# A change to a kernel

A Trainium2 kernel in Tile for eight cores. Each change is traced through the code before it is run; then its result is given, and at the end why.

## The inputs

From the reference program:

~~~python
D_MODEL = 1024
BATCH = 1
SEQ = 512
DEPTH = 1
MLA_HEADS = 8
MLA_Q_LORA = 256
MLA_KV_LORA = 256
MLA_NOPE = 64
MLA_ROPE = 32
MLA_V = 64
ROPE_THETA = 10000.0
DIL_PAIRS = ((128, 1), (512, 4), (2048, 16))
DIL_GROUPS = 3
DIL_HEADS_PER_GROUP = 4
DIL_HEAD_DIM = 128
DIL_HEADS = DIL_GROUPS * DIL_HEADS_PER_GROUP
MEM_LEN = 256
MEM_HEADS = 4
MEM_HEAD_DIM = 128
D_FF = 2816
N_BRANCHES = 3
Q_BLOCK = 128
EPS = 1e-5
ALPHA = (2 * DEPTH) ** 0.25
BETA = (8 * DEPTH) ** -0.25
MLA_OUT = MLA_HEADS * MLA_V
DIL_OUT = DIL_HEADS_PER_GROUP * DIL_HEAD_DIM
DIL_QKV = 3 * DIL_HEADS * DIL_HEAD_DIM
MEM_OUT = MEM_HEADS * MEM_HEAD_DIM
GATE_COLS = N_BRANCHES * D_MODEL
IN_SPLITS = (MLA_Q_LORA, MLA_KV_LORA, MLA_ROPE, DIL_QKV, MEM_OUT, GATE_COLS)
IN_COLS = MLA_Q_LORA + MLA_KV_LORA + MLA_ROPE + DIL_QKV + MEM_OUT + GATE_COLS
kernel_name = "hybrid_gated_mla_dilated_mem_encoder"
_first_inputs = setup_float32
_narrow_inputs = setup_float32
~~~

The reference program's inputs, by name, type and shape, before any split over the cores:

~~~text
x: bfloat16 [1, 512, 1024]
mem: bfloat16 [1, 256, 1024]
w_in: bfloat16 [1, 1024, 8736]
mla_q_norm: bfloat16 [1, 256]
mla_kv_norm: bfloat16 [1, 256]
w_uq: bfloat16 [1, 256, 768]
w_ukv: bfloat16 [1, 256, 1024]
w_mem_kv: bfloat16 [1, 1024, 1024]
w_br_mla: bfloat16 [1, 512, 1024]
w_br_dil: bfloat16 [1, 512, 1024]
w_br_mem: bfloat16 [1, 512, 1024]
w_o: bfloat16 [1, 1024, 1024]
ffn1_w_gate: bfloat16 [1, 1024, 2816]
ffn1_w_up: bfloat16 [1, 1024, 2816]
ffn1_w_down: bfloat16 [1, 2816, 1024]
ffn2_w_gate: bfloat16 [1, 1024, 2816]
ffn2_w_up: bfloat16 [1, 1024, 2816]
ffn2_w_down: bfloat16 [1, 2816, 1024]
ln1_g: bfloat16 [1, 1024]
ln1_b: bfloat16 [1, 1024]
ln2_g: bfloat16 [1, 1024]
ln2_b: bfloat16 [1, 1024]
ln3_g: bfloat16 [1, 1024]
ln3_b: bfloat16 [1, 1024]
~~~

## The kernel

This version passes the check below. Parts that the changes do not touch are left out, as marked.

~~~python
import contextlib
import numpy as np
import ml_dtypes
import concourse.bass as bass
from concourse import mybir
BF = mybir.dt.bfloat16
F32 = mybir.dt.float32
I32 = mybir.dt.int32
AF = mybir.ActivationFunctionType
OP = mybir.AluOpType
AX = mybir.AxisListType
GROUPS = [list(range(8))]
ALPHA = 2.0 ** 0.25
# ... lines 14 to 59 left out
def kernel(tc, ins, outs):
    nc = tc.nc
    V, S, G, PE, SP = nc.vector, nc.scalar, nc.gpsimd, nc.tensor, nc.sync
# ... lines 63 to 74 left out
    with contextlib.ExitStack() as es:
        W = es.enter_context(tc.sbuf_pool(name="wts", bufs=1))
        A = es.enter_context(tc.sbuf_pool(name="acts", bufs=1))
        T = es.enter_context(tc.sbuf_pool(name="tmp", bufs=2))
        P = es.enter_context(tc.psum_pool(name="ps", bufs=1))
        es.enter_context(tc.manual_schedule())
        def mmp(shape=(128, 512), dt=F32, name="mm"):
            return P.tile(list(shape), dt, name=name, tag="mm", bufs=4)
        def accp(shape=(128, 512), dt=F32, name="acc"):
            return P.tile(list(shape), dt, name=name, tag="acc", bufs=2)
        def tpp(shape=(128, 1024), dt=BF, name="tp"):
            return P.tile(list(shape), dt, name=name, tag="tp", bufs=1)
        def stp(shape=(128, 512), dt=F32, name="st"):
            return P.tile(list(shape), dt, name=name, tag="st", bufs=1)
        def mm(o, lhsT, rhs, start, stop, **k):
            return PE.matmul(o, lhsT=lhsT, rhs=rhs, start=start, stop=stop, **k)
        def evac(eng, o, i, scale=None):
            if eng == "V":
                if scale is None:
                    return V.tensor_copy(o, i)
                return V.tensor_scalar(out=o, in0=i, scalar1=scale, scalar2=None, op0=OP.mult)
            if scale is None:
                return S.copy(o, i)
            return S.activation(o, i, AF.Copy, scale=scale)
        wsrc = W.tile([128, 512], BF, name="wsrc")
        V.memset(wsrc[:], 1.0)
        epst = W.tile([128, 1], F32, name="epst")
        V.memset(epst[:], EPS)
        def preload(func):
            d = T.tile([128, 1], F32, name="preload")
            S.activation(d[:], epst[:], func)
        def warm(n, cols=512):
            ps = mmp(name="warm")
            for i in range(n):
                mm(ps[:, :cols], wsrc[:, 0:128], wsrc[:, :cols], True, True)
        hold = []
        def load(o, i, **k):
            d = SP.dma_start(out=o, in_=i, **k)
            while hold:
                tc.add_manual_dep(d.ins, hold.pop().ins.name, SYNC)
            return d
        kp = "(k p) f -> p k f"
        x_nat = W.tile([128, 4, 1024], BF, name="x_nat", tag="xw")
        xv = ins["x"][0].rearrange("(t p) d -> p t d", p=128)
        wg1 = W.tile([128, 8, 352], BF, name="wg1", tag="wg")
# ... lines 120 to 127 stand in the diff
        load(x_nat[:, 2:4, :], xv[:, 2:4, :])
        pid = SP.partition_id()
        head = pid // 2
        half = pid % 2
        pid_v = V.partition_id()
        half_v = pid_v % 2
        srcs_v = (pid_v // 2) % 2
        def load_down(i):
            wd = W.tile([128, 3, 1024], BF, name=f"wd{i}", tag="wd")
            src = ins[f"ffn{i}_w_down"][0]
            load(wd[:, 0:2, :], src[0:256, :].rearrange("(m p) d -> p m d", p=128))
            load(wd[0:96, 2, :], src[256:352, :])
            return wd
        wd1 = load_down(1)
        load(cst[:, 1:4, :], consts_d[:, 1:4, :])
        xo_nat = A.tile([64, 1024], BF, name="xo_nat")
        load(xo_nat[:], ins["x"][0].rearrange("(j r) d -> r j d", r=8)[bass.ds(pid, 1), :, :])
        eyea = W.tile([128, 128], F32, name="eyea")
        load(eyea[:], eyea_d[:])
        lnt = W.tile([128, 6, 8], BF, name="lnt")
        ln_nat = W.tile([48, 128], BF, name="ln_nat")
        for i in range(3):
            for k, nm in enumerate("gb"):
                load(ln_nat[16 * i + 8 * k:16 * i + 8 * k + 8, :], ins[f"ln{i + 1}_{nm}"][0].rearrange("(k p) -> k p", k=8))
        win = ins["w_in"][0].rearrange("(k p) c -> p k c", k=8)
        wdil = W.tile([128, 8, 9, 128], BF, name="wdil", tag="dw")
        dilv = win[:, :, 544:5152].rearrange("p k (g h c) -> p k g h c", g=9, h=4)
# ... lines 155 to 167 stand in the diff
        g_all = A.tile([128, 8, 3, 2, 32], BF, name="g_all")
        m_in = A.tile([128, 8, 64], BF, name="m_in")
# ... lines 170 to 179 stand in the diff
            inc = cc.remote_dma_broadcast_einops(o, i, remote_sem=sem, **kw)
            cc.wait_inc(sem, inc, acquire=[o if acquire is None else acquire])
        xT = W.tile([128, 8, 2, 8, 32], BF, name="xT", tag="xtw")
        def transpose_x(t):
            for h in range(2):
                tp = P.tile([128, 4, 16, 8], BF, name="tpx", tag="mm", bufs=4)
                for d in range(4):
# ... lines 187 to 198 stand in the diff
                        for dt in range(d0, d0 + 4):
# ... lines 200 to 208 stand in the diff
                k = 128 if m < 2 else 96
                ps = f.ps[m]
# ... lines 211 to 255 stand in the diff
                V.tensor_tensor(out=t1[:], in0=f.y, in1=bc(mu), op=OP.subtract)
                V.tensor_tensor(out=t1[:], in0=t1[:], in1=gb(0), op=OP.mult)
                V.reciprocal(rstd[:], rstd[:])
                V.tensor_tensor(out=t1[:], in0=t1[:], in1=bc(rstd[:]), op=OP.mult)
                r = V.tensor_tensor(out=outv, in0=t1[:], in1=gb(1), op=OP.add)
                f.t1, f.b = t1, gb(1)
# ... lines 262 to 274 stand in the diff
        transpose_x(2)
        transpose_x(3)
        rsA = fA.down("VSVS")
        tp = tpp((128, 8, 64))
        for dt in range(8):
            PE.transpose(tp[:, dt, :], xo_nat[:, 128 * dt:128 * dt + 128], ident[0:64, 0:64])
        V.tensor_copy(xoT[:], tp[:])
# ... lines 282 to 309 stand in the diff
        load(wc[:, 4:8, 0:544], win[:, 4:8, 0:544])
        cng = W.tile([128, 4], BF, name="cng")
        load(cng[:, 0:2], ins["mla_q_norm"][0].rearrange("(k p) -> p k", p=128), allow_slow_non_contiguous=True)
        load(cng[:, 2:4], ins["mla_kv_norm"][0].rearrange("(k p) -> p k", p=128), allow_slow_non_contiguous=True)
        kcs = W.tile([128, 64], F32, name="kcs")
# ... lines 315 to 323 stand in the diff
        v0 = A.tile([128, 4, 128], BF, name="v0")
        v12 = A.tile([128, 2, 2, 128], BF, name="v12")
        def select(hf):
            hv = h1all[:, hf].rearrange("p (u s b) d j -> p u s b d j", u=2, s=2)
            for u in range(2):
                V.tensor_copy(h1sel[:, :, :, hf, u, :], hv[:, u, bass.ds(half_v, 1), :, :, :].rearrange("p s b d j -> p (s b) d j"))
        def proj_kv0(hf, eng):
            pk = mmp((128, 2, 256))
            for k in range(2):
                for dt in range(8):
                    mm(pk[:, k, :], wdil[:, dt, 3 + 3 * k, :], h1all[:, hf, :, dt, :], dt == 0, dt == 7)
            evac(eng, kv0T[:, :, hf, :], pk[:])
        def proj_q(hf, pq, q):
            for dt in range(8):
                mm(pq[:, q, :], wdil[:, dt, q, :] if q < 3 else wmq[:, dt, :], h1sel[:, :, dt, hf].rearrange("p b u j -> p b (u j)"), dt == 0, dt == 7)
        def evac_q(hf, pq, eng):
            evac(eng, qT[:, :, :, hf].rearrange("p q b u j -> p q b (u j)"), pq[:].rearrange("p q (b f) -> p q b f", b=2), scale=128.0 ** -0.5)
        def proj_k(hf, eng):
            pk = mmp((128, 2, 128))
            for g in range(2):
                for dt in range(8):
                    mm(pk[:, g, :], wdil[:, dt, 4 + g, :], h1sel[:, :, dt, hf].rearrange("p b u j -> p b (u j)"), dt == 0, dt == 7)
            evac(eng, kT[:, :, :, hf].rearrange("p q b u j -> p q b (u j)"), pk[:].rearrange("p q (b f) -> p q b f", b=2))
        def proj_gate(hf, b):
            pg = mmp((128, 8, 32))
            for dt in range(8):
                mm(pg[:], wgt[:, dt, 128 * b:128 * b + 128], h1all[:, hf, :, dt, :], dt == 0, dt == 7)
# ... lines 351 to 357 stand in the diff
        proj_q(0, pq, 1)
        lnB.stats()
        h1B = lnB.finish(h1own[:, 1])
        proj_q(0, pq, 2)
        proj_q(0, pq, 3)
# ... lines 363 to 369 stand in the diff
        pc = stp((128, 5, 64))
        for t in range(5):
            k = 128 if t < 4 else 64
            o = pc[:, t, :] if t < 4 else pc[64:128, t, :]
            for dt in range(8):
                mm(o, wc[:, dt, 128 * t:128 * t + k], h1own[:, :, dt, :], dt == 0, dt == 7)
        c32 = A.tile([128, 4, 64], F32, name="c32")
        csq = A.tile([128, 4, 64], BF, name="csq")
        S.activation(csq[:], pc[:, 0:4, :], AF.Square)
        kt = A.tile([128, 64], F32, name="kt")
        V.tensor_tensor(out=kt[64:128, :], in0=pc[64:128, 4, :], in1=kcs[64:128, :], op=OP.mult)
        V.tensor_tensor(out=c32[:], in0=pc[:, 0:4, :], in1=cng[:].unsqueeze(2).to_broadcast([128, 4, 64]), op=OP.mult)
        ga = [proj_gate(0, 0)]
        pst = stp((128, 3, 64))
        for q in range(2):
            for t in range(2):
                mm(pst[:, q, :], ones_c, csq[:, 2 * q + t, :], t == 0, t == 1)
        mm(pst[64:128, 2, :], lm[64:128, :], kt[64:128, :], True, True)
        crs = A.tile([128, 128], F32, name="crs")
        S.activation(crs[:].rearrange("p (q j) -> p q j", q=2), pst[:, 0:2, :], AF.Sqrt, bias=epst[:])
        S.copy(c_own[64:128, 4, :], pst[64:128, 2, :])
        V.reciprocal(crs[:], crs[:])
        for q in range(2):
            cd = V.tensor_tensor(out=c_own[:, 2 * q:2 * q + 2, :], in0=c32[:, 2 * q:2 * q + 2, :],
                                 in1=crs[:, 64 * q:64 * q + 64].unsqueeze(1).to_broadcast([128, 2, 64]), op=OP.mult)
        xchg(c_all[:], c_own[:], repeat="R p t j -> S p R t j")
        hold.append(h1B)
        wuq = W.tile([128, 2, 128], BF, name="wuq")
        load(wuq[:, :, 0:96], ins["w_uq"][0].rearrange("(k p) c -> p k c", p=128))
        wukv = W.tile([128, 2, 128], BF, name="wukv")
# ... lines 400 to 423 stand in the diff
            g()
        select(1)
        proj_kv0(1, "S")
        pq = mmp((128, 4, 128))
        for q in range(4):
            proj_q(1, pq, q)
        evac_q(1, pq, "V")
        proj_k(1, "V")
        tp = tpp((128, 4, 128))
        for k in range(4):
            PE.transpose(tp[:, k, :], kv0T[:, 1, k // 2, 128 * (k % 2):128 * (k % 2) + 128], ident)
        evac("V", v0[:], tp[:])
        G.tensor_copy(wuq[:, :, 96:112], wuq[:, :, 80:96])
        G.tensor_copy(wuq[:, :, 112:128], wuq[:, :, 64:80])
        qx = A.tile([128, 512], F32, name="qx")
        kx = A.tile([128, 512], F32, name="kx")
        vx = A.tile([128, 4, 2, 64], BF, name="vx")
        ps = mmp()
        for k in range(2):
            mm(ps[:], wuq[:, k, :], c_all[:, :, k, :], k == 0, k == 1)
        V.tensor_tensor(out=qx[:], in0=ps[:], in1=tqs[:], op=OP.mult)
        ps = mmp()
        for k in range(2):
            mm(ps[0:64, :], wukv[:, k, 0:64], c_all[:, :, 2 + k, :], k == 0, k == 1)
        S.copy(kx[0:64, :], ps[0:64, :])
        V.tensor_copy(kx[64:128, :].rearrange("p (r j) -> p r j", r=8), c_all[64:128, :, 4, :])
        ps = mmp((128, 4, 64))
        for t in range(4):
            for e in range(2):
                for k in range(2):
                    mm(ps[64 * e:64 * e + 64, t, :], c_all[:, 2 * t + e, 2 + k, :], wukv[:, k, 64:128], k == 0, k == 1)
        V.tensor_copy(vx[:, :, 0, :], ps[:])
        S.copy(vx[:, :, 1, :], ps[:])
# ... lines 457 to 463 stand in the diff
            def s1(f):
                f.ps = mmp()
                mm(f.ps[:], qx[:, 128 * f.t:128 * f.t + 128], kx[:], True, True)
            def s2(f):
                nm = T.tile([128, 1], F32, name="nm")
                V.tensor_reduce(out=nm[:], in_=f.ps[:], axis=AX.X, op=OP.max, negate=True)
                f.pr = T.tile([128, 512], BF, name="pr", bufs=3)
                f.den = T.tile([128, 1], F32, name="den", bufs=3)
                S.activation(f.pr[:], f.ps[:], AF.Exp, bias=nm[:], accum_out=f.den[:])
            def s4(f):
                rd = T.tile([128, 1], F32, name="rd")
                V.reciprocal(rd[:], f.den[:])
                V.tensor_scalar(out=f.pr[:], in0=f.pr[:], scalar1=rd[:], scalar2=None, op0=OP.mult)
            def s5(f):
                tp = tpx((128, 4, 128))
                for k in range(4):
                    PE.transpose(tp[:, k, :], f.pr[:, 128 * k:128 * k + 128], ident)
                f.pT = T.tile([128, 4, 128], BF, name="pT")
                evac("S", f.pT[:], tp[:])
            def s7(f):
# ... lines 484 to 491 stand in the diff
                f.b = b
            def s1(f):
                b = f.b
                f.ps0, f.ps1 = mmp(), mmp()
                q = lambda g: qT[:, g, b].rearrange("p h u j -> p (h u j)")
                mm(f.ps0[:], q(0), kv0T[:, 0].rearrange("p h f -> p (h f)"), True, True)
                for g in range(2):
                    mm(f.ps1[:, 128 * g:128 * g + 128], q(1 + g), kT[:, g, b].rearrange("p h u j -> p (h u j)"), True, True)
                mm(f.ps1[:, 256:512], q(3), kmT[:], True, True)
            def s2(f):
                b = f.b
                sb = T.tile([128, 768], F32, name="sb", bufs=1)
                mx = T.tile([128, 4], F32, name="mx")
                nx = T.tile([128, 2], F32, name="nx")
                V.tensor_tensor_reduce(out=sb[:, 0:512], in0=f.ps0[:], in1=bias[:, b, 0:512], scale=1.0, scalar=-3.0e38, op0=OP.add, op1=OP.max, accum_out=mx[:, 0:1])
                V.tensor_tensor_reduce(out=sb[:, 512:768], in0=f.ps1[:, 0:256], in1=bias[:, b, 512:768], scale=1.0, scalar=mx[:, 0:1], op0=OP.add, op1=OP.max, accum_out=mx[:, 1:2])
                V.tensor_reduce(out=nx[:, 1:2], in_=f.ps1[:, 256:512], axis=AX.X, op=OP.max, negate=True)
                V.tensor_scalar(out=nx[:, 0:1], in0=mx[:, 1:2], scalar1=-1.0, scalar2=None, op0=OP.mult)
                f.pr = T.tile([128, 1024], BF, name="prd")
                f.den = T.tile([128, 2], F32, name="dend")
                S.activation(f.pr[:, 0:768], sb[:], AF.Exp, bias=nx[:, 0:1], accum_out=f.den[:, 0:1])
                S.activation(f.pr[:, 768:1024], f.ps1[:, 256:512], AF.Exp, bias=nx[:, 1:2], accum_out=f.den[:, 1:2])
            def s4(f):
                rd = T.tile([128, 2], F32, name="rdd")
                V.reciprocal(rd[:], f.den[:])
                V.tensor_scalar(out=f.pr[:, 0:768], in0=f.pr[:, 0:768], scalar1=rd[:, 0:1], scalar2=None, op0=OP.mult)
                V.tensor_scalar(out=f.pr[:, 768:1024], in0=f.pr[:, 768:1024], scalar1=rd[:, 1:2], scalar2=None, op0=OP.mult)
            def s5(f):
                tp = tpx((128, 8, 128))
                for k in range(8):
                    PE.transpose(tp[:, k, :], f.pr[:, 128 * k:128 * k + 128], ident)
                f.pT = T.tile([128, 8, 128], BF, name="pTd")
                evac("V", f.pT[:], tp[:])
            def s7(f):
                b = f.b
                po = accp((128, 2, 2, 2, 32))
                for k in range(6):
                    mm(po[:, 0], v0[:, k, :] if k < 4 else v12[:, b, k - 4, :], f.pT[:, k, :], k == 0, k == 5)
                for k in range(2):
                    mm(po[:, 1], vm[:, k, :], f.pT[:, 6 + k, :], k == 0, k == 1)
                av = a_in[:].rearrange("p (u s b) (x j) -> p u s b x j", u=2, s=2, x=4)
                for s in range(2):
# ... lines 534 to 543 stand in the diff
                for dt in range(8):
                    mm(pv[:].rearrange("p g c -> p (g c)"), h1sel[:, b, dt].rearrange("p h u j -> p (h u j)"), wdil[:, dt, 7:9, :], dt == 0, dt == 7)
                evac("V", v12[:, b], pv[:])
# ... lines 547 to 558 stand in the diff
                mm(ps[:, 0:256], wmem[:, dt, 0, :], memT[:, dt, :], dt == 0, dt == 7)
            for mt in range(2):
                for dt in range(8):
                    mm(ps[:, 256 + 128 * mt:384 + 128 * mt], memT[:, dt, 128 * mt:128 * mt + 128], wmem[:, dt, 1, :], dt == 0, dt == 7)
            evac("V", kmT[:], ps[:, 0:256])
            evac("S", vm[:], ps[:, 256:512].rearrange("p (m c) -> p m c", m=2))
        tpi = [0]
        def tpx(shape):
# ... lines 567 to 573 stand in the diff
                if i < n:
                    its[i].s1()
                    its[i].s2()
                if 0 <= i - lags[0] < n:
                    its[i - lags[0]].s4()
                if i in fills:
                    fills[i]()
                if 0 <= i - lags[1] < n:
# ... lines 582 to 589 stand in the diff
        load(wg2[:], ins["ffn2_w_gate"][0].rearrange(kp, k=8))
# ... lines 591 to 690 stand in the diff
~~~

## The check

Each version is built for the chip and then run in the instruction-level simulator with its race detector on. The run must end, and the outputs must be finite and agree with the reference within bounds. A version can fail by a data race, a semaphore race, a deadlock, NaN or inf, wrong values, a read of memory that it has not written, or a refusal by the build. The simulator fills memory that was never written with NaN and refuses most reads of bytes that still belong to an earlier tile. Tile gives a tile its slot at its first write; tiles of one tag take their slots in the order in which the code first writes them, while other ready work may be reordered; a deadlock over slots is found when the kernel is built.

## Change 1, to the kernel above

~~~diff
--- before.py
+++ after.py
@@ -120,8 +120,9 @@
         wu1 = W.tile([128, 8, 352], BF, name="wu1", tag="wu")
         cst = W.tile([128, 4, 128], BF, name="cst")
         ident, ident4, ones_d, ones_c = (cst[:, i, :] for i in range(4))
-        load(x_nat[:, 0:2, :], xv[:, 0:2, :])
         load(cst[:, 0, :], consts_d[:, 0, :])
+        load(x_nat[:, 0, :], xv[:, 0, :])
+        load(x_nat[:, 1, :], xv[:, 1, :])
         for k in range(2):
             load(wg1[:, 4 * k:4 * k + 4, :], ins["ffn1_w_gate"][0].rearrange(kp, k=8)[:, 4 * k:4 * k + 4, :])
         load(wu1[:], ins["ffn1_w_up"][0].rearrange(kp, k=8))
@@ -155,13 +156,17 @@
         def load_dil(*gs):
             for g in gs:
                 load(wdil[:, :, g, :], dilv[:, :, g, bass.ds(head, 1), :])
-        load_dil(3, 6)
+        load_dil(3, 6, 0)
         rs_in = [A.tile([128, 8, 8, 32], BF, name=f"rsin{h}") for h in range(2)]
         rs_out = [A.tile([128, 8, 8, 32], BF, name=f"rsout{h}") for h in range(2)]
         h1own = A.tile([128, 2, 8, 32], BF, name="h1own")
         h1all = A.tile([128, 2, 8, 8, 32], BF, name="h1all")
-        h2own = A.tile([128, 2, 8, 32], BF, name="h2own")
-        h2all = h1all
+        CH = ((0, 16), (16, 48), (48, 64))
+        h2own = [A.tile([128, 8, b - a], BF, name=f"h2own{a}") for a, b in CH]
+        h1flat = h1all[:].rearrange("p h r d j -> p (h r d j)")
+        h2all = [h1flat[:, 64 * a:64 * b].rearrange("p (r d j) -> p r d j", r=8, d=8) for a, b in CH]
+        rin2 = [rs_in[i][:].rearrange("p s d j -> p (s d j)")[:, o:o + 64 * (b - a)].rearrange("p (s d j) -> p s d j", s=8, d=8) for (i, o), (a, b) in zip(((0, 0), (1, 0), (0, 1024)), CH)]
+        rout2 = [rs_out[i][:].rearrange("p s d j -> p (s d j)")[:, o:o + 64 * (b - a)].rearrange("p (s d j) -> p s d j", s=8, d=8) for (i, o), (a, b) in zip(((0, 0), (1, 0), (0, 1024)), CH)]
         c_own = A.tile([128, 5, 64], BF, name="c_own")
         c_all = A.tile([128, 8, 5, 64], BF, name="c_all")
         g_in = A.tile([128, 8, 3, 2, 32], BF, name="g_in")
@@ -170,10 +175,13 @@
         m_all = A.tile([128, 8, 64], BF, name="m_all")
         a_in = A.tile([128, 8, 128], BF, name="a_in")
         a_all = A.tile([128, 8, 128], BF, name="a_all")
-        f_in = [A.tile([128, 256], BF, name=f"f_in{h}") for h in range(2)]
-        f_all = [h1all[:, h].rearrange("p r d j -> p r (d j)") for h in range(2)]
+        f_in = [A.tile([4 * (b - a), 256], BF, name=f"f_in{a}") for a, b in CH]
+        f_all = [c_all[0:64].rearrange("p r t j -> p (r t j)")[:, 0:2048].rearrange("p (r f) -> p r f", r=8),
+                 h1flat[:, 0:2048].rearrange("p (r f) -> p r f", r=8),
+                 h1flat[0:64, 2048:4096].rearrange("p (r f) -> p r f", r=8)]
+        opad = A.tile([128, 8, 112], BF, name="opad")
         shared = [t[:] for t in rs_out] + [h1all[:], c_all[:], g_all[:], m_all[:], a_all[:]]
-        cc = es.enter_context(tc.collective(replica_groups=GROUPS, shared_outs=shared, sems=14))
+        cc = es.enter_context(tc.collective(replica_groups=GROUPS, shared_outs=shared, sems=17))
         sems = list(cc.sems)
         def xchg(o, i, acquire=None, **kw):
             sem = sems.pop(0)
@@ -187,12 +195,12 @@
                     PE.transpose(tp[:, d], x_nat[:, t, 128 * (4 * h + d):128 * (4 * h + d) + 128], ident)
                 evac("VS"[h], xT[:, 4 * h:4 * h + 4, t // 2, :, 16 * (t % 2):16 * (t % 2) + 16].rearrange("p d r j -> p d j r"), tp[:])
         class Ffn:
-            def __init__(f, i, hf, rhs, wg, wu, wd):
-                f.i, f.hf, f.rhs, f.w, f.wd = i, hf, rhs, (wg, wu), wd
-                f.hT = T.tile([128, 3, 256], BF, name="hT")
-                f.ps, f.vv = [], []
+            def __init__(f, n, rhs, wg, wu, wd, rin, rout):
+                f.n, f.rhs, f.w, f.wd, f.rin, f.rout = n, rhs, (wg, wu), wd, rin, rout
+                f.hT = T.tile([128, 3, 8 * n], BF, name="hT")
+                f.vv = []
             def gates(f):
-                f.ps = [mmp((128, 2, 256)) for _ in range(3)]
+                f.ps = [mmp((128, 2, 8 * f.n)) for _ in range(3)]
                 for d0 in (0, 4):
                     for m in range(3):
                         k = 128 if m < 2 else 96
@@ -200,9 +208,9 @@
                             mm(f.ps[m][:k, 0, :], f.w[0][:, dt, 128 * m:128 * m + k], f.rhs(dt), dt == 0, dt == 7)
                 for m in range(3):
                     k = 128 if m < 2 else 96
-                    th = T.tile([128, 256], F32, name="th")
+                    th = T.tile([128, 8 * f.n], F32, name="th")
                     S.activation(th[:k], f.ps[m][:k, 0, :], AF.Tanh, scale=0.5)
-                    vv = T.tile([128, 256], F32, name="vv", bufs=3)
+                    vv = T.tile([128, 8 * f.n], F32, name="vv", bufs=3)
                     V.scalar_tensor_tensor(out=vv[:k], in0=th[:k], scalar=1.0, in1=f.ps[m][:k, 0, :], op0=OP.add, op1=OP.mult)
                     f.vv.append(vv)
             def up(f, m):
@@ -211,45 +219,55 @@
                 for dt in range(8):
                     mm(ps[:k, 1, :], f.w[1][:, dt, 128 * m:128 * m + k], f.rhs(dt), dt == 0, dt == 7)
                 V.tensor_tensor(out=f.hT[:k, m, :], in0=f.vv[m][:k], in1=ps[:k, 1, :], op=OP.mult)
-            def down(f, engs="SVSV"):
-                dst = rs_in[f.hf]
-                for d2 in range(4):
-                    ps = mmp((128, 2, 8, 32))
-                    for d in range(2):
+            def down(f, engs):
+                per = 2 if f.n == 32 else 4
+                for i, e in enumerate(engs):
+                    ps = mmp((128, per, 8, f.n))
+                    for d in range(per):
                         for m in range(3):
                             k = 128 if m < 2 else 96
-                            mm(ps[:, d, :, :], f.wd[:k, m, 128 * (2 * d2 + d):128 * (2 * d2 + d) + 128], f.hT[:k, m, :], m == 0, m == 2)
-                    last = evac(engs[d2], dst[:, :, 2 * d2:2 * d2 + 2, :], ps[:].rearrange("p d r j -> p r d j"))
-                xchg(rs_out[f.hf][:], dst[:], rearrange="R p S d j -> S p R d j")
+                            c = 128 * (per * i + d)
+                            mm(ps[:, d, :, :], f.wd[:k, m, c:c + 128], f.hT[:k, m, :], m == 0, m == 2)
+                    last = evac(e, f.rin[:, :, per * i:per * i + per, :], ps[:].rearrange("p d r j -> p r d j"))
+                xchg(f.rout, f.rin, rearrange="R p S d j -> S p R d j")
                 return last
-        def rs_start(res):
-            acc = accp((128, 8, 32))
+        def rs_start(res, n=32, tag="acc"):
+            acc = P.tile([128, 8, n], F32, name="acc", tag=tag, bufs=2 if tag == "acc" else 1)
             mm(acc[:], eyea[:], res, True, False)
             return acc
-        def rs_sum(acc, hf):
+        def rs_sum(acc, rout, start=False):
             for r in range(8):
-                mm(acc[:], ident4, rs_out[hf][:, r, :, :], False, r == 7)
+                mm(acc[:], ident4, rout[:, r], start and r == 0, r == 7)
+        def rs_tree(rout, res, n):
+            t4 = T.tile([128, 4, 8, n], F32, name="t4", tag="sb", bufs=1)
+            V.tensor_tensor(out=t4[:], in0=rout[:, 0:4], in1=rout[:, 4:8], op=OP.add)
+            V.tensor_tensor(out=t4[:, 0:2], in0=t4[:, 0:2], in1=t4[:, 2:4], op=OP.add)
+            V.tensor_tensor(out=t4[:, 0], in0=t4[:, 0], in1=t4[:, 1], op=OP.add)
+            V.scalar_tensor_tensor(out=t4[:, 0], in0=t4[:, 0], scalar=0.25 / ALPHA, in1=res, op0=OP.mult, op1=OP.add)
+            y = T.tile([128, 8, n], F32, name="yt", bufs=1)
+            V.tensor_scalar(out=y[:], in0=t4[:, 0], scalar1=ALPHA, scalar2=None, op0=OP.mult)
+            return y
         class Ln:
-            def __init__(f, idx, y):
-                f.idx, f.y = idx, y
-                f.ysq = T.tile([128, 8, 32], BF, name="ysq")
-                f.ybf = T.tile([128, 8, 32], BF, name="ybf")
+            def __init__(f, idx, y, n=32):
+                f.idx, f.y, f.n = idx, y, n
+                f.ysq = T.tile([128, 8, n], BF, name="ysq")
+                f.ybf = T.tile([128, 8, n], BF, name="ybf")
                 V.tensor_copy(f.ybf[:], y)
                 S.activation(f.ysq[:], f.ybf[:], AF.Square)
             def stats(f):
-                f.st = stp((128, 2, 32))
+                f.st = stp((128, 2, f.n))
                 for k, src in enumerate((f.ybf, f.ysq)):
                     for dt in range(8):
                         mm(f.st[:, k, :], ones_d, src[:, dt, :], dt == 0, dt == 7)
             def finish(f, outv):
-                nm2 = T.tile([128, 32], F32, name="nm2")
-                rstd = T.tile([128, 32], F32, name="rstd")
-                mut = T.tile([128, 32], F32, name="mu")
+                nm2 = T.tile([128, f.n], F32, name="nm2")
+                rstd = T.tile([128, f.n], F32, name="rstd")
+                mut = T.tile([128, f.n], F32, name="mu")
                 mu = mut[:]
                 V.tensor_copy(mu, f.st[:, 0, :])
-                bc = lambda a: a.unsqueeze(1).to_broadcast([128, 8, 32])
-                gb = lambda k: lnt[:, 2 * f.idx + k, :].unsqueeze(2).to_broadcast([128, 8, 32])
-                t1 = T.tile([128, 8, 32], F32, name="ln_t1")
+                bc = lambda a: a.unsqueeze(1).to_broadcast([128, 8, f.n])
+                gb = lambda k: lnt[:, 2 * f.idx + k, :].unsqueeze(2).to_broadcast([128, 8, f.n])
+                t1 = T.tile([128, 8, f.n], F32, name="ln_t1")
                 V.scalar_tensor_tensor(out=nm2[:], in0=mu, scalar=-1.0, in1=mu, op0=OP.mult, op1=OP.mult)
                 V.tensor_tensor(out=nm2[:], in0=f.st[:, 1, :], in1=nm2[:], op=OP.add)
                 S.activation(rstd[:], nm2[:], AF.Sqrt, bias=epst[:])
@@ -262,13 +280,13 @@
                 return r
             def copy32(f, out32):
                 G.tensor_tensor(out=out32, in0=f.t1[:], in1=f.b, op=OP.add)
-        h1f = A.tile([128, 2, 8, 32], F32, name="h1f")
-        h2f = A.tile([128, 2, 8, 32], F32, name="h2f")
+        h1f = A.tile([128, 8, 64], F32, name="h1f")
+        h2f = [A.tile([128, 8, b - a], F32, name=f"h2f{a}") for a, b in CH]
         xoT = A.tile([128, 8, 64], F32, name="xoT")
         warm(8)
         transpose_x(0)
         transpose_x(1)
-        fA = Ffn(0, 0, lambda dt: xT[:, dt, 0], wg1, wu1, wd1)
+        fA = Ffn(32, lambda dt: xT[:, dt, 0], wg1, wu1, wd1, rs_in[0][:], rs_out[0][:])
         fA.gates()
         for m in range(3):
             fA.up(m)
@@ -282,28 +300,29 @@
         tp = tpp((128, 48))
         PE.transpose(tp[:], ln_nat[:], ident[0:48, 0:48])
         V.tensor_copy(lnt[:].rearrange("p a k -> p (a k)"), tp[:])
-        fB = Ffn(0, 1, lambda dt: xT[:, dt, 1], wg1, wu1, wd1)
+        fB = Ffn(32, lambda dt: xT[:, dt, 1], wg1, wu1, wd1, rs_in[1][:], rs_out[1][:])
         fB.gates()
         preload(AF.Sqrt)
-        accA = rs_start(xoT[:, :, 0:32])
-        rs_sum(accA, 0)
-        lnA = Ln(0, accA[:])
+        accA = accp((128, 8, 32))
+        rs_sum(accA, rs_out[0], True)
+        yA = T.tile([128, 8, 32], F32, name="yt", bufs=1)
+        V.scalar_tensor_tensor(out=yA[:], in0=xoT[:, :, 0:32], scalar=ALPHA, in1=accA[:], op0=OP.mult, op1=OP.add)
+        lnA = Ln(0, yA[:])
         fB.up(0)
         lnA.stats()
         h1A = lnA.finish(h1own[:, 0])
         xchg(h1all[:, 0], h1own[:, 0], repeat="R p d j -> S p R d j")
-        lnA.copy32(h1f[:, 0])
+        lnA.copy32(h1f[:, :, 0:32])
         fB.up(1)
         fB.up(2)
+        rsB = fB.down("SSSS")
         accB = rs_start(xoT[:, :, 32:64])
-        rsB = fB.down("SSSS")
         hold.append(rsA)
         wmq = W.tile([128, 8, 128], BF, name="wmq")
-        load_dil(0, 1, 2)
+        load_dil(1, 2)
         load(wmq[:], win[:, :, 5152:5664].rearrange("p k (h c) -> p k h c", h=4)[:, :, bass.ds(head, 1), :])
-        load_dil(4)
+        load_dil(4, 5)
         hold.append(h1A)
-        load_dil(5)
         wc = W.tile([128, 8, 576], BF, name="wc", tag="cw")
         load(wc[:, 0:4, 0:544], win[:, 0:4, 0:544])
         hold.append(rsB)
@@ -315,9 +334,11 @@
         load(kcs[64:128, :], kown_d[bass.ds(pid, 1), :, :])
         lm = W.tile([128, 64], F32, name="lm")
         load(lm[64:128, :], lmat_d[64:128, :])
+        mem_nat = A.tile([128, 2, 1024], BF, name="mem_nat")
+        load(mem_nat[:], ins["mem"][0].rearrange("(m p) d -> p m d", p=128))
         wgt = W.tile([128, 8, 384], BF, name="wgt")
         load(wgt[:], win[:, :, 5664:8736].rearrange("p k (r c) -> p k r c", r=8)[:, :, bass.ds(pid, 1), :])
-        h1sel = A.tile([128, 2, 8, 2, 2, 32], BF, name="h1sel")
+        h1sel = A.tile([128, 2, 8, 2, 2, 32], BF, name="h1sel", tag="hs")
         qT = A.tile([128, 4, 2, 2, 2, 32], BF, name="qT")
         kT = A.tile([128, 2, 2, 2, 2, 32], BF, name="kT")
         kv0T = A.tile([128, 2, 2, 256], BF, name="kv0T")
@@ -351,7 +372,7 @@
             return lambda: S.activation(g_in[:, :, b, hf, :], pg[:], AF.Tanh, scale=0.5)
         select(0)
         proj_kv0(0, "S")
-        rs_sum(accB, 1)
+        rs_sum(accB, rs_out[1])
         lnB = Ln(0, accB[:])
         pq = mmp((128, 4, 128))
         proj_q(0, pq, 0)
@@ -363,7 +384,14 @@
         evac_q(0, pq, "S")
         proj_k(0, "S")
         xchg(h1all[:, 1], h1own[:, 1], repeat="R p d j -> S p R d j")
-        lnB.copy32(h1f[:, 1])
+        lnB.copy32(h1f[:, :, 32:64])
+        memT = A.tile([128, 8, 256], BF, name="memT")
+        for mt in range(2):
+            for h in range(2):
+                tp = P.tile([128, 4, 128], BF, name="tpm", tag="mm", bufs=4)
+                for d in range(4):
+                    PE.transpose(tp[:, d, :], mem_nat[:, mt, 128 * (4 * h + d):128 * (4 * h + d) + 128], ident)
+                evac("S", memT[:, 4 * h:4 * h + 4, 128 * mt:128 * mt + 128], tp[:])
         G.tensor_copy(wc[:, :, 544:560], wc[:, :, 528:544])
         G.tensor_copy(wc[:, :, 560:576], wc[:, :, 512:528])
         G.memset(c_own[0:64, 4, :], 0.0)
@@ -400,24 +428,24 @@
         load(wukv[:], ins["w_ukv"][0].rearrange("(k p) c -> p k c", p=128))
         tqs = W.tile([128, 512], F32, name="tqs")
         load(tqs[:], tq_d[:])
+        load_dil(7)
         hold.append(cd)
-        load_dil(7, 8)
+        load_dil(8)
         slp = W.tile([128, 4], F32, name="slp")
         load(slp[:], slopes_d[bass.ds(pid, 1), :, :])
         dists = W.tile([128, 2, 768], BF, name="dists")
         load(dists[:], dist_d[bass.ds(half, 1), :, :, :])
-        mem_nat = A.tile([128, 2, 1024], BF, name="mem_nat")
-        load(mem_nat[:], ins["mem"][0].rearrange("(m p) d -> p m d", p=128))
         wmem = W.tile([128, 8, 2, 128], BF, name="wmem")
         memv = ins["w_mem_kv"][0].rearrange("(k p) (t h c) -> p k t h c", k=8, t=2, h=4)
         for t in range(2):
             load(wmem[:, :, t, :], memv[:, :, t, bass.ds(head, 1), :])
-        wbm = W.tile([128, 4, 1024], BF, name="wbm", tag="xw")
-        load(wbm[:], ins["w_br_mla"][0].rearrange("(h p) c -> p h c", p=128))
         wbd = [W.tile([128, 4, 1024], BF, name="wbdil", tag="xtw"), W.tile([128, 4, 1024], BF, name="wbmem", tag="cw")]
         load(wbd[0][:], ins["w_br_dil"][0].rearrange("(h p) c -> p h c", p=128))
         load(wbd[1][:], ins["w_br_mem"][0].rearrange("(h p) c -> p h c", p=128))
+        wbm = W.tile([128, 4, 1024], BF, name="wbm", tag="xw")
+        load(wbm[:], ins["w_br_mla"][0].rearrange("(h p) c -> p h c", p=128))
         wo = W.tile([128, 8, 1024], BF, name="wo", tag="dw")
+        wov = ins["w_o"][0].rearrange("(k p) c -> p k c", p=128)
         ga += [proj_gate(0, 1), proj_gate(0, 2)]
         preload(AF.Tanh)
         for g in ga:
@@ -457,7 +485,6 @@
         kmT = A.tile([128, 256], BF, name="kmT")
         vm = A.tile([128, 2, 128], BF, name="vm")
         bias = A.tile([128, 2, 768], F32, name="bias")
-        memT = A.tile([128, 8, 256], BF, name="memT")
         class Mla:
             def __init__(f, t):
                 f.t = t
@@ -484,8 +511,9 @@
                 po = accp((128, 128))
                 for k in range(4):
                     mm(po[:], vx[:, k].rearrange("p e c -> p (e c)"), f.pT[:, k, :], k == 0, k == 3)
-                V.tensor_scalar(out=m_in[:, 2 * f.t:2 * f.t + 2, :], in0=po[:].rearrange("p (r j) -> p r j", r=2), scalar1=slp[:, 3:4], scalar2=None, op0=OP.mult)
+                r = V.tensor_scalar(out=m_in[:, 2 * f.t:2 * f.t + 2, :], in0=po[:].rearrange("p (r j) -> p r j", r=2), scalar1=slp[:, 3:4], scalar2=None, op0=OP.mult)
                 if f.t == 3:
+                    f.last = r
                     xchg(m_all[:], m_in[:], rearrange="R p S j -> S p R j")
         class Dil:
             def __init__(f, b):
@@ -534,10 +562,10 @@
                     f.last = evac("VS"[s], av[:, :, s, b, :, :], po[:].rearrange("p x h u j -> p u (x h) j"), scale=0.5)
                 if b == 1:
                     xchg(a_all[:], a_in[:], rearrange="R p S f -> S p R f")
-        def fill_gates():
-            for b in range(3):
-                proj_gate(1, b)()
-            xchg(g_all[:].rearrange("p r b h j -> p r (b h j)"), g_in[:].rearrange("p s b h j -> p s (b h j)"), rearrange="R p S f -> S p R f", acquire=g_all[:])
+        def fill_gate(b):
+            proj_gate(1, b)()
+            if b == 2:
+                xchg(g_all[:].rearrange("p r b h j -> p r (b h j)"), g_in[:].rearrange("p s b h j -> p s (b h j)"), rearrange="R p S f -> S p R f", acquire=g_all[:])
         def fill_v12():
             for b in range(2):
                 pv = mmp((128, 2, 128))
@@ -547,12 +575,6 @@
         def fill_bias():
             for g, (lo, hi) in enumerate(((0, 512), (512, 640), (640, 768))):
                 S.activation(bias[:, :, lo:hi], dists[:, :, lo:hi], AF.Copy, scale=slp[:, g:g + 1])
-        def fill_mem_t():
-            for mt in range(2):
-                tp = tpx((128, 1024))
-                for dt in range(8):
-                    PE.transpose(tp[:, 128 * dt:128 * dt + 128], mem_nat[:, mt, 128 * dt:128 * dt + 128], ident)
-                evac("VS"[mt], memT[:, :, 128 * mt:128 * mt + 128], tp[:].rearrange("p (d t) -> p d t", d=8))
         def fill_mem_kv():
             ps = mmp()
             for dt in range(8):
@@ -567,7 +589,7 @@
             tpi[0] += 1
             return P.tile(list(shape), BF, name="tpa", tag=("tp", "st")[tpi[0] % 2], bufs=1)
         fill_bias()
-        items = [Mla(t) for t in range(4)] + [Dil(b) for b in range(2)]
+        items = [Mla(0), Mla(1), Dil(0), Dil(1), Mla(2), Mla(3)]
         def pipe(its, fills, lags=(1, 2, 3)):
             n = len(its)
             for i in range(n + lags[2]):
@@ -582,8 +604,10 @@
                     its[i - lags[1]].s5()
                 if 0 <= i - lags[2] < n:
                     its[i - lags[2]].s7()
-        pipe(items, {0: fill_v12, 1: fill_mem_t, 3: fill_mem_kv, 5: fill_gates})
-        load(wo[:], ins["w_o"][0].rearrange("(k p) c -> p k c", p=128))
+        pipe(items, {0: fill_v12, 1: fill_mem_kv, 3: lambda: fill_gate(0), 4: lambda: fill_gate(1), 5: lambda: fill_gate(2)})
+        load(wo[:, 0:4, :], wov[:, 0:4, :])
+        hold.append(items[3].last)
+        load(wo[:, 4:8, :], wov[:, 4:8, :])
         hold.append(items[-1].last)
         wg2 = W.tile([128, 8, 352], BF, name="wg2", tag="wg")
         wu2 = W.tile([128, 8, 352], BF, name="wu2", tag="wu")
@@ -591,100 +615,100 @@
         load(wu2[:], ins["ffn2_w_up"][0].rearrange(kp, k=8))
         wd2 = load_down(2)
         preload(AF.Sqrt)
+        gv = g_all[:].rearrange("p r k h j -> p (r k) (h j)").rearrange("p (b c) j -> p c b j", b=3)
+        gy = A.tile([128, 2, 8, 64], F32, name="gy", tag="hs")
+        mrg = A.tile([128, 8, 64], BF, name="mrg")
+        def branch(w, src):
+            ps = mmp((128, 8, 64))
+            for c in range(8):
+                for h in range(4):
+                    mm(ps[:, c, :], w[:, h, 128 * c:128 * c + 128], src[:, h], h == 0, h == 3)
+            return ps
+        def gated(o, x, ps, a, b):
+            V.scalar_tensor_tensor(out=o, in0=gv[:, :, x, a:b], scalar=1.0, in1=ps[:, :, a:b], op0=OP.add, op1=OP.mult)
+        acc2 = [rs_start(h1f[:, :, a:b], b - a, t) for (a, b), t in zip(CH, ("acc", "acc", "tp"))]
+        asel = A.tile([128, 4, 2, 64], BF, name="asel")
+        V.tensor_copy(asel[:].rearrange("p h x j -> p h (x j)"),
+                      a_all[:].rearrange("p (h s) f -> p h s f", s=2)[:, :, bass.ds(srcs_v, 1), :].rearrange("p h s f -> p h (s f)"))
+        for x in range(2):
+            gated(gy[:, x], 1 + x, branch(wbd[x], asel[:, :, x]), 0, 64)
+        G.tensor_tensor(out=gy[:, 0], in0=gy[:, 0], in1=gy[:, 1], op=OP.add)
         msel = A.tile([128, 4, 64], BF, name="msel")
         mv = m_all[:].rearrange("p (h e) j -> p h e j", e=2)
         V.tensor_tensor(out=msel[:], in0=mv[:, :, 0, :], in1=mv[:, :, 1, :], op=OP.add)
-        asel = A.tile([128, 4, 2, 64], BF, name="asel")
-        mrg = A.tile([128, 2, 8, 32], BF, name="mrg")
-        gv = g_all[:].rearrange("p r k h j -> p (r k) h j").rearrange("p (b c) h j -> p c b h j", b=3)
-        gyt = [T.tile([128, 3, 8, 32], F32, name="gy") for _ in range(2)]
-        bps = {}
-        def branch(hf, x, fin=True):
-            ts = slice(32 * hf, 32 * hf + 32)
-            ps = bps[hf, x] = mmp((128, 8, 32))
-            for c in range(8):
-                ct = slice(128 * c, 128 * c + 128)
-                for h in range(4):
-                    lhsT, rhs = (wbm[:, h, ct], msel[:, h, ts]) if x == 0 else (wbd[x - 1][:, h, ct], asel[:, h, x - 1, ts])
-                    mm(ps[:, c, :], lhsT, rhs, h == 0, h == 3)
-            if fin:
-                branch_v(hf, x)
-        def branch_v(hf, x):
-            gy = gyt[hf]
-            V.scalar_tensor_tensor(out=gy[:, x], in0=gv[:, :, x, hf, :], scalar=1.0, in1=bps[hf, x][:], op0=OP.add, op1=OP.mult)
-            if x == 1:
-                V.tensor_tensor(out=gy[:, 0], in0=gy[:, 0], in1=gy[:, 1], op=OP.add)
-            if x == 2:
-                V.tensor_tensor(out=mrg[:, hf], in0=gy[:, 0], in1=gy[:, 2], op=OP.add)
-        def w_out(hf, acc):
+        pm = branch(wbm, msel)
+        for a, b in ((0, 16), (16, 64)):
+            gated(gy[:, 1, :, a:b], 0, pm, a, b)
+            V.tensor_tensor(out=mrg[:, :, a:b], in0=gy[:, 0, :, a:b], in1=gy[:, 1, :, a:b], op=OP.add)
+        def w_out(c):
+            a, b = CH[c]
             for dt in range(8):
                 for ct in range(8):
-                    mm(acc[:, dt, :], wo[:, ct, 128 * dt:128 * dt + 128], mrg[:, hf, ct, :], False, dt == 7 and ct == 7)
-        acc2 = [rs_start(h1f[:, h]) for h in range(2)]
-        branch(0, 0)
-        branch(1, 0)
-        warm(5)
-        V.tensor_copy(asel[:].rearrange("p h x j -> p h (x j)"),
-                      a_all[:].rearrange("p (h s) f -> p h s f", s=2)[:, :, bass.ds(srcs_v, 1), :].rearrange("p h s f -> p h (s f)"))
-        branch(0, 1)
-        branch(0, 2)
-        branch(1, 1, False)
-        branch(1, 2, False)
-        yb = T.tile([128, 2, 8, 32], F32, name="yb", tag="sb", bufs=1)
-        for x in (1, 2):
-            S.copy(yb[:, x - 1], bps[1, x][:])
-        for x in (1, 2):
-            g1 = T.tile([128, 8, 32], F32, name="g1", bufs=1)
-            G.tensor_scalar(out=g1[:], in0=gv[:, :, x, 1, :], scalar1=1.0, scalar2=None, op0=OP.add)
-            G.tensor_tensor(out=g1[:], in0=g1[:], in1=yb[:, x - 1], op=OP.mult)
-            G.tensor_tensor(out=(gyt[1][:, 0] if x == 1 else mrg[:, 1]), in0=g1[:], in1=gyt[1][:, 0], op=OP.add)
-        w_out(0, acc2[0])
-        l2A = Ln(1, acc2[0][:])
-        l2A.stats()
-        l2A.finish(h2own[:, 0])
-        xchg(h2all[:, 0], h2own[:, 0], repeat="R p d j -> S p R d j")
-        w_out(1, acc2[1])
-        l2B = Ln(1, acc2[1][:])
-        warm(3)
-        l2B.stats()
-        warm(6)
-        l2B.finish(h2own[:, 1])
-        xchg(h2all[:, 1], h2own[:, 1], repeat="R p d j -> S p R d j")
-        l2A.copy32(h2f[:, 0])
-        l2B.copy32(h2f[:, 1])
+                    mm(acc2[c][:, dt, :], wo[:, ct, 128 * dt:128 * dt + 128], mrg[:, ct, a:b], False, dt == 7 and ct == 7)
+            return Ln(1, acc2[c][:], b - a)
+        def send2(c):
+            l2[c].finish(h2own[c][:])
+            xchg(h2all[c], h2own[c][:], repeat="R p d j -> S p R d j")
+        l2 = [w_out(0)]
+        warm(2)
+        l2[0].stats()
+        l2.append(w_out(1))
+        send2(0)
+        l2[1].stats()
+        l2.append(w_out(2))
+        send2(1)
         preload(AF.Tanh)
-        def store(hf, o):
-            tp = tpp((128, 2, 128))
-            for dt in range(8):
-                PE.transpose(tp[16 * dt // 32 * 32:16 * dt // 32 * 32 + 32, dt % 2, :], o[:, dt, :], ident)
-            V.tensor_copy(f_in[hf][:], tp[:].rearrange("p a b -> p (a b)"))
-            xchg(f_all[hf], f_in[hf][:], repeat="R t f -> S t R f")
-            ov = out[0].rearrange("(h j r) (q d) -> h q j r d", h=2, r=8, q=4)
+        G.memset(opad[:], 0.0)
+        l2[0].copy32(h2f[0][:])
+        l2[1].copy32(h2f[1][:])
+        l2[2].stats()
+        F = [Ffn(b - a, lambda dt, c=c: h2all[c][:, :, dt, :], wg2, wu2, wd2, rin2[c], rout2[c]) for c, (a, b) in enumerate(CH)]
+        def store(c, o):
+            a, b = CH[c]
+            n = b - a
+            if n == 32:
+                tp = tpp((128, 2, 128))
+                for dt in range(8):
+                    q = dt // 2
+                    PE.transpose(tp[32 * q:32 * q + 32, dt % 2, :], o[:, dt, :], ident)
+            else:
+                tp = tpp((64, 2, 128), F32)
+                for e in range(2):
+                    for q in range(4):
+                        mm(tp[:, e, :], opad[:, 2 * q + e, 48 - 16 * q:112 - 16 * q], ident, q == 0, q == 3)
+            V.tensor_copy(f_in[c][:], tp[:].rearrange("p a b -> p (a b)"))
+            xchg(f_all[c], f_in[c][:], repeat="R t f -> S t R f")
+            ov = out[0].rearrange("(j r) (q d) -> q j r d", r=8, q=4)
             for q in range(4):
-                (SP, (SP, S)[hf])[q % 2].dma_start(out=ov[hf, q], in_=f_all[hf][32 * q:32 * q + 32])
-        o3 = [A.tile([128, 8, 32], BF, name=f"o3{h}") for h in range(2)]
-        fA = Ffn(1, 0, lambda dt: h2all[:, 0, :, dt, :], wg2, wu2, wd2)
-        fB = Ffn(1, 1, lambda dt: h2all[:, 1, :, dt, :], wg2, wu2, wd2)
-        fA.gates()
+                (SP, (SP, S)[c == 2])[q % 2].dma_start(out=ov[q, a:b], in_=f_all[c][n * q:n * q + n])
+        def norm3(c, y):
+            n = CH[c][1] - CH[c][0]
+            f = Ln(2, y, n)
+            f.stats()
+            o = opad[:, :, 48:64] if n == 16 else T.tile([128, 8, 32], BF, name="o3")[:]
+            f.finish(o)
+            return o
+        F[0].gates()
         for m in range(3):
-            fA.up(m)
-        fA.down("VSVS")
-        fB.gates()
+            F[0].up(m)
+        send2(2)
+        l2[2].copy32(h2f[2][:])
+        F[0].down("VS")
+        F[1].gates()
+        for m in range(3):
+            F[1].up(m)
+        F[1].down("VSVS")
+        F[2].gates()
         preload(AF.Sqrt)
-        acc = rs_start(h2f[:, 0])
-        rs_sum(acc, 0)
-        l3A = Ln(2, acc[:])
-        fB.up(0)
-        l3A.stats()
-        l3A.finish(o3[0][:])
-        fB.up(1)
-        fB.up(2)
-        acc = rs_start(h2f[:, 1])
-        fB.down("SVSV")
-        store(0, o3[0])
-        warm(8, 256)
-        rs_sum(acc, 1)
-        l3B = Ln(2, acc[:])
-        l3B.stats()
-        l3B.finish(o3[1][:])
-        store(1, o3[1])
+        y = rs_tree(rout2[0], h2f[0][:], 16)
+        for m in range(3):
+            F[2].up(m)
+        o = norm3(0, y[:])
+        F[2].down("VS")
+        store(0, o)
+        y = rs_tree(rout2[1], h2f[1][:], 32)
+        store(1, norm3(1, y[:]))
+        acc = rs_start(h2f[2][:], 16)
+        warm(4, 256)
+        rs_sum(acc, rout2[2])
+        store(2, norm3(2, acc[:]))
~~~

### Trace

1. The hunks, in order.
- Loads: `ident` before `x_nat`, which splits in two; `load_dil(3, 6, 0)`.
- Chunks `CH` of 16, 32 and 16 tokens; views `h2all`, `rin2`, `rout2`, `f_all`; new `opad`; 17 semaphores.
- Loads of sizes: `Ffn`, `rs_start` and `Ln` take sizes, `down` uses `f.n`, `rs_sum` takes `rout`; `rs_tree` is new.
- First FFN: `yA` replaces a PSUM residual; `fB.down` precedes `accB`.
- `mem_nat` and `memT` move earlier; the `memT` transposes use tag "mm".
- Weight loads are reordered.
- Attention items and fills are reordered; gates become three fills.
- `gy` takes tag "hs" with `h1sel`; third accumulator takes tag "tp".
- Tail: three sends, three FFN chunks, three stores.

2. Are there enough semaphores? Calls of `xchg`: rsA, h1A, rsB, h1B, c_all, g_all, a_all and m_all make 8. Three `send2`, three `down` and three `store` make 9 more. The total is 17, equal to `sems=17`, each popped once.

3. Are loads complete and free of a cycle? The `wdil` indices are 3, 6, 0, 1, 2, 4, 5, 7, 8, all nine. `proj_q(0, pq, 0)` finds index 0 early. The load held by `cd` is index 8; `cd` needs `wc`, `cng`, `kcs` and `lm`, which precede it on SP. `mem_nat` is issued before the load held by `h1B`, so PE's `memT` transposes do not depend on that hold. `items[3]` is `Dil(1)`, which sets `f.last`; `items[-1]` is `Mla(3)`, where the new `f.last = r` supplies the attribute. Both dependencies point to work already issued.

4. Do the chunk views cover the right bytes? `h1flat` has 4096 columns. `h2all` takes 0:1024, 1024:3072, 3072:4096. `rin2` takes 0:1024 and 1024:2048 of buffer 0 and all 2048 of buffer 1; `rout2` is alike. `f_all[0]` takes 2048 of 2560 columns of `c_all` on partitions 0-63, `f_all[1]` columns 0:2048, `f_all[2]` columns 2048:4096 on 64 partitions. Shapes agree: 8·256 = 2048.

5. Can a peer overwrite bytes still being read here? A peer's `send2(0)` follows its `gated`, which needs every core's `g_all`. That send follows `proj_gate(1, 2)`, whose matmuls are the late reads of `h1all`; the selected copies feed the earlier attention. `f_all[1]` covers `h2all[0]` and half of `h2all[1]`. A peer's `store(1)` needs `rout2[1]` from all cores, sent after `F[1].up` has read `h2all[1]`. At that time `F[2]` may read columns 3072:4096, which are disjoint. `f_all[2]` overlaps `h2all[2]`, but waits for everyone's `F[2].down`. `f_all[0]` lies in `c_all`, whose projections precede every `m_all` send. Each overlap is ordered by the data exchange itself.

6. Do staging buffers collide? `F[2].down` writes `rs_in[0]` columns 1024:2048 while chunk 0's send used 0:1024, and receives into 1024:2048 while `rs_tree` reads 0:1024. The bytes are separate, and the semaphores differ.

7. Does the FFN arithmetic fit? For n=16, `f.ps[m]` is [128, 2, 128] and the rhs is [128, 8, 16], 128 columns. `down` with `per = 4` makes 4·8·16·4 = 2048 bytes, one bank; trips "VS" write d 0:4 and 4:8. For n=32, `per = 2` also gives 2048 bytes, in four trips. Three `hT` tiles over two slots: the third is first written in `F[2].up`, after `F[0].down`. The `vv` tiles of one chunk are consumed before the next `gates`.

8. Are the residual sums equivalent? `yA` starts its sum with `start and r == 0`, then adds `ALPHA` times `xoT`. `rs_tree` folds 8 to 4 to 2 to 1, then computes ALPHA·(sum·0.25/ALPHA + res) = 0.25·sum + ALPHA·res. The constants behind `ident4` and `eyea` are left out; the names and the printed factor agree. `accB` is still opened by `rs_start` before `rs_sum`.

9. Can PSUM tags jam? `acc2` takes "acc", "acc", "tp". The last `tpx` users finish in `pipe`; the next "tp" user is `store(0)`, after `send2(2)` has read the third accumulator. For "st", the first stats are finished by `send2(0)` before `l2[1].stats()`; the second by `send2(1)` before `l2[2].stats()`; the third by `send2(2)` before `norm3`. In `pipe`, `Dil` takes two "mm" banks and consumes them in its `s2`; one fill bank fits alongside.

10. Does bank-wide clearing hurt? The Trainium skill's PSUM page says a first matmul clears written bits over its whole bank in its quadrants, not data. In `branch` each `c` closes its four matmuls before the next starts. In the padded store each `e` closes its four `q` first. `acc2` is opened once over all its columns, and `w_out` only adds.

11. Are attention inputs ready in the new order? At i=2 `Dil(0).s1` needs `kmT`, filled at i=1 from the already transposed `memT`. `v12` is filled at i=0. `vm` and `v12` are first read in `s7` at i=5. The gate fills at 3, 4 and 5 write branches 0, 1 and 2, and only the last sends.

12. Is the merge right? `gv` flattens r·3+k as b·8+c, as before, and joins h and j into 64 tokens. `gy` is 2·8·64·4 = 4096 bytes, the same as `h1sel`, whose reads end in `fill_v12`. G adds `gy[:, 1]` into `gy[:, 0]`; only then does V rewrite `gy[:, 1]` for MLA, a tracked overwrite. G touches SBUF only. `mrg` receives 0:16 and 16:64, all 64 columns, before the corresponding `w_out`; `w_out(1)` reads 16:48 of the second write.

13. Is the padded store right? `opad` is zeroed on G before `norm3(0)` writes 48:64. With q=0 the window 48:112 puts data in rows 0-15; q=1 uses 32:96, rows 16-31; q=3 uses 0:64, rows 48-63. Every other row adds zero. The fp32 output [64, 2, 128] is 1 KiB. Row 16q+j holds column pair 2q+e, matching `ov[q, a:b]` and `f_all[c][n * q:n * q + n]`. Chunk 2 rewrites the same 48:64 after chunk 0's matmuls have read them.

14. Do `Ln` tiles survive? `ln_t1` has two slots: sends 0 and 1 fill them, both `copy32` calls follow, then `send2(2)` takes the first again. `ybf` of the third is written after `l2[0].stats`. `yt` of chunk 0 is read by `norm3(0)` before chunk 1's `rs_tree`.

15. Is space at risk? Additions: `opad` 1792, one `f_in` 512, `yt` 1024, and the "sb" slot grows by 1024. Removed are the two 3072-byte `gy` slots and `g1`, 1024. The net is lower.

16. No printed line gives a failure. The riskiest access is the remote write of `f_all[1]` over `h2all[1]`; it is closed because `store(1)` needs `rout2[1]` from every core, sent after that core's `F[1].up`. The forecast is a pass, with residual doubt in the unprinted collective helpers.

Verdict before the run: it passes the check (chance of passing: 80 in 100).

### Result

The version passed the check.

## Why change 1 passed

A near version failed with a data race:

~~~text
concourse.bass_interp.WorkerRaceCondition: Worker process crashed during simulation: 1 (exit code 1), 2 (exit code 1), 3 (exit code 1), 5 (exit code 1), 6 (exit code 1), 7 (exit code 1), 8 (exit code 1)
Worker 1 raised bass_rust.RaceCondition: Multi-core race on rsout0_149: prior op issued by core 3, current op issued by core 3 (detected on core 0)
WRITE(rsout0_149) without proper synchronization with prior op WRITE(rsout0_149) that updates collective_11_88 to 4, but this WRITE only waited on collective_11_88 >= 0.
[cut]
~~~

From that version to this one:

~~~diff
--- before.py
+++ after.py
@@ -166,6 +166,6 @@
         h1flat = h1all[:].rearrange("p h r d j -> p (h r d j)")
         h2all = [h1flat[:, 64 * a:64 * b].rearrange("p (r d j) -> p r d j", r=8, d=8) for a, b in CH]
-        rin2 = [rs_in[i][:].rearrange("p s d j -> p (s d j)")[:, 0:64 * (b - a)].rearrange("p (s d j) -> p s d j", s=8, d=8) for i, (a, b) in zip((0, 1, 0), CH)]
-        rout2 = [rs_out[i][:].rearrange("p s d j -> p (s d j)")[:, 0:64 * (b - a)].rearrange("p (s d j) -> p s d j", s=8, d=8) for i, (a, b) in zip((0, 1, 0), CH)]
+        rin2 = [rs_in[i][:].rearrange("p s d j -> p (s d j)")[:, o:o + 64 * (b - a)].rearrange("p (s d j) -> p s d j", s=8, d=8) for (i, o), (a, b) in zip(((0, 0), (1, 0), (0, 1024)), CH)]
+        rout2 = [rs_out[i][:].rearrange("p s d j -> p (s d j)")[:, o:o + 64 * (b - a)].rearrange("p (s d j) -> p s d j", s=8, d=8) for (i, o), (a, b) in zip(((0, 0), (1, 0), (0, 1024)), CH)]
         c_own = A.tile([128, 5, 64], BF, name="c_own")
         c_all = A.tile([128, 8, 5, 64], BF, name="c_all")
~~~

The easiest place to break is the third use of `rs_out[0]`. `F[0].down("VS")` and `F[2].down("VS")` both push into it on every core. The near version gave both chunks columns 0:1024 through `zip((0, 1, 0), CH)`. Its message reports two writes of `rsout0` by core 3, detected on core 0, the second having waited only for `collective_11_88 >= 0`. Counting `xchg` calls from 0, number 11 is `F[0].down`; taking the semaphore's name for that slot, the pair is `F[0].down` followed by `F[2].down`. The diff bears this out: the overlap of these two is the only one it removes from `rsout0`, and the version then passes.

Before its second push core 3 has finished its own `rs_tree(rout2[0], ...)`. That shows that every core's slice reached core 3, not that core 3's slice reached core 0 or was read there. Core 0's `store(0, o)` would say so, but it is issued after `F[2].down` and nothing there waits for it.

This version's `((0, 0), (1, 0), (0, 1024))` places chunk 2 in columns 1024:2048, so there is no shared byte left to order. `rin2` moves likewise. The earlier contents of those columns were read by the first `rs_sum`, before exchanges that every core had to receive.

The deciding rule, that a push needs evidence from the receiver before it rewrites the same bytes, comes from the message and from what `cc.wait_inc` does: it only declares that the semaphore will gain a count, and this core's later accesses to the acquired buffer wait for it, so it tells a sender nothing about its slice on another core.

The trace in hindsight. The forecast was right. Step 6 decided it: "columns 1024:2048 while chunk 0's send used 0:1024, and receives into 1024:2048 while `rs_tree` reads 0:1024". Recounted, 64·16 = 1024 columns per small chunk, so the halves of the 2048-column buffer are separate. The trace named another access, `f_all[1]` over `h2all[1]`, as the riskiest; its argument there holds, but the near run shows the break came at `rs_out[0]`.



Steps 8 and 16 touched code that is not printed: the constants behind `ident4` and `eyea`, and the collective helpers. The pass settles both doubts for the simulator only; no chip run is shown.

To carry over. When a change splits an exchange into more chunks than there are receive buffers, compare the byte ranges of every pair of pushes into one buffer; where they overlap, look for a message from the receiver that the second push waits for, since the sender's own completed receive of the first exchange does not supply it.
